# A change to a kernel

A Trainium2 kernel in Tile. Each change is traced through the code before it is run; then its result is given, and at the end why.

## The inputs

From the reference program:

~~~python
D_MODEL = 1024
BATCH = 1
SEQ = 1024
DEPTH = 1
MEM_LEN = 256
RET_HEADS = 4
RET_HEAD_DIM = 128
RET_WIDTH = RET_HEADS * RET_HEAD_DIM
DIFF_HEADS = 4
DIFF_HALF_DIM = 64
DIFF_V_DIM = 2 * DIFF_HALF_DIM
DIFF_WIDTH = DIFF_HEADS * DIFF_V_DIM
MIX_WIDTH = RET_WIDTH + DIFF_WIDTH
IN_COLS = 4 * RET_WIDTH + 3 * DIFF_WIDTH
MEM_HEADS = 4
MEM_HEAD_DIM = D_MODEL // MEM_HEADS
D_FF = 2816
CHUNK = 128
Q_BLOCK = 128
EPS = 1e-6
NEG_BIG = -1e30
kernel_name = "hybrid_retention_diffattn_macaron"
_drawn_inputs = setup_inputs
def setup_inputs(seed: int = 0) -> dict:
    key = jax.random.key(seed)
    ks = iter(jax.random.split(key, 40))
    def dense(fan_in, fan_out):
        return jax.random.normal(next(ks), (DEPTH, fan_in, fan_out), jnp.float32) * fan_in ** -0.5
    def gain(n):
        return 1.0 + 0.02 * jax.random.normal(next(ks), (DEPTH, n), jnp.float32)
    def small(n):
        return 0.1 * jax.random.normal(next(ks), (DEPTH, n), jnp.float32)
    return {
        "x": jax.random.normal(next(ks), (BATCH, SEQ, D_MODEL), jnp.float32),
        "mem": jax.random.normal(next(ks), (BATCH, MEM_LEN, D_MODEL), jnp.float32),
        "norm_ffn1": gain(D_MODEL),
        "ffn1_w1": dense(D_MODEL, D_FF),
        "ffn1_w3": dense(D_MODEL, D_FF),
        "ffn1_w2": dense(D_FF, D_MODEL),
        "norm_mix": gain(D_MODEL),
        "w_in": dense(D_MODEL, IN_COLS),
        "ret_norm": gain(RET_HEAD_DIM),
        "diff_q_norm": gain(DIFF_HALF_DIM),
        "diff_k_norm": gain(DIFF_HALF_DIM),
        "lambda_q1": small(DIFF_HALF_DIM),
        "lambda_k1": small(DIFF_HALF_DIM),
        "lambda_q2": small(DIFF_HALF_DIM),
        "lambda_k2": small(DIFF_HALF_DIM),
        "diff_norm": gain(DIFF_V_DIM),
        "w_out": dense(MIX_WIDTH, D_MODEL),
        "norm_mem_q": gain(D_MODEL),
        "norm_mem_kv": gain(D_MODEL),
        "mem_w_q": dense(D_MODEL, D_MODEL),
        "mem_w_kv": dense(D_MODEL, 2 * D_MODEL),
        "mem_q_norm": gain(MEM_HEAD_DIM),
        "mem_k_norm": gain(MEM_HEAD_DIM),
        "mem_w_o": dense(D_MODEL, D_MODEL),
        "norm_ffn2": gain(D_MODEL),
        "ffn2_w1": dense(D_MODEL, D_FF),
        "ffn2_w3": dense(D_MODEL, D_FF),
        "ffn2_w2": dense(D_FF, D_MODEL),
        "norm_out": gain(D_MODEL),
    }
def setup_inputs(seed=0):
    import zlib
    import numpy as np
    out = dict(_drawn_inputs(seed))
    spreads = {}
    factors = {'norm_ffn1': 5.005,
     'ret_norm': 7.787,
     'diff_q_norm': 5.885,
     'diff_k_norm': 5.821,
     'lambda_k2': 3.257,
     'diff_norm': 6.088,
     'norm_mem_q': 8.0,
     'norm_mem_kv': 8.0,
     'mem_q_norm': 8.0,
     'mem_k_norm': 8.0,
     'norm_ffn2': 8.0,
     'norm_out': 2.736}
    for name, (base, spread) in spreads.items():
        noise = np.random.default_rng([zlib.crc32(name.encode()), seed]).standard_normal(out[name].shape)
        drawn = base * np.exp(spread * noise) if base else spread * noise
        out[name] = __import__('jax').numpy.asarray(drawn.astype(out[name].dtype))
    for name, factor in factors.items():
        out[name] = (out[name] * factor).astype(out[name].dtype)
    return out
~~~

## The kernel

This version passes the check below. Parts that the changes do not touch are left out, as marked.

~~~python
from contextlib import ExitStack
from itertools import chain
import math
import numpy as np
import concourse.bass as bass
import concourse.tile as tile
from concourse import bacc, mybir
from concourse.bass_utils import run_bass_kernel_spmd
from concourse.masks import make_identity
F32 = mybir.dt.float32
F32R = mybir.dt.float32r
# ... lines 12 to 17 stand in the diff
H = 512
NK = 8
M = 256
NF = 22
CF = 2
EPS = 1e-6
LAM_INIT = 0.2
G_FFN1, G_MIX, G_MEMQ, G_MEMKV, G_FFN2, G_OUT = 0, 8, 16, 24, 32, 40
G_RET, G_DQ0, G_DQ1, G_DK, G_DN, G_MQ, G_MK = 48, 49, 50, 51, 52, 53, 55
G_N = 57
U_W13, U_W2A = 0, 44
U_FFN = 66
U_IN = 66
U_OUT = U_IN + 28
U_KV = U_OUT + 8
U_Q = U_KV + 16
U_O = U_Q + 8
U_F2 = U_O + 8
U_N = U_F2 + U_FFN
class Layer:
    def __init__(self, ctx, tc, x, mem, wts, gains, lam, ret_c, alibi, out):
        self.tc, self.nc = tc, tc.nc
        self.x_in, self.mem_in, self.wts, self.alibi, self.out = x, mem, wts, alibi, out
        self.const = ctx.enter_context(tc.tile_pool(name="const", bufs=1))
        self.wr = ctx.enter_context(tc.tile_pool(name="wr", bufs=3))
        self.wp = ctx.enter_context(tc.tile_pool(name="wp", bufs=12))
        self.ap = ctx.enter_context(tc.tile_pool(name="ap", bufs=32))
        self.tp = ctx.enter_context(tc.tile_pool(name="tp", bufs=6))
        self.sp = ctx.enter_context(tc.tile_pool(name="sp", bufs=4))
        self.dp = ctx.enter_context(tc.tile_pool(name="dp", bufs=1, space=bass.MemoryType.DRAM))
        self.pm = ctx.enter_context(tc.tile_pool(name="pm", bufs=4, space=bass.MemoryType.PSUM))
# ... lines 49 to 65 stand in the diff
        return self.pl.tile(list(shape), F32, name="big", tag="big")
    def consts(self, gains, lam, ret_c):
        nc, c = self.nc, self.const
# ... lines 69 to 77 stand in the diff
        make_identity(nc, self.ident)
        self.bd = c.tile([P, P], F32, name="bd")
        nc.vector.memset(self.bd, 0.0)
        nc.vector.memset(self.bd[0:64, 0:64], 1.0)
        nc.vector.memset(self.bd[64:128, 64:128], 1.0)
        self.lnb = c.tile([P, 1], F32, name="lnb")
        nc.vector.memset(self.lnb, -20.0 * math.log(2.0))
        pr = self.t([P, 2, 64])
        nc.vector.tensor_tensor(pr, lt[:, 0:4:2], lt[:, 1:4:2], op=ALU.mult)
# ... lines 87 to 103 stand in the diff
    def split(self, full, hi, lo):
        self.nc.scalar.copy(hi, full)
        self.flip ^= 1
        eng = self.nc.vector if self.flip else self.nc.gpsimd
        eng.tensor_tensor(lo, full, hi.bitcast(F32), op=ALU.subtract)
    def mm3(self, ps, w, x, start, stop):
        mm = self.nc.tensor.matmul
        mm(ps, w[0], x[0], start=start, stop=False)
        mm(ps, w[0], x[1], start=False, stop=False)
        mm(ps, w[1], x[0], start=False, stop=stop)
    def rstd(self, ps, n, out):
# ... lines 115 to 139 stand in the diff
        acc = None
        for x in xs:
            sq = self.a(x.shape)
            nc.scalar.activation(sq, x, AF.Square)
            if acc is None:
                acc = sq
# ... lines 146 to 165 stand in the diff
        xn = []
        for h in range(2):
            xn.append(self.scaled(self.x[h], gain))
            acc = self.squares(self.x[h])
            self.late[h] = (acc, r[:, h], None if rt is None else rt[:, 4 * h:4 * h + 4])
        return xn, r
    def due(self, h):
        if self.late[h] is not None:
# ... lines 174 to 238 stand in the diff
            for j in range(2):
                w = self.weight(U_KV + 2 * hd + j)
                ps = self.mm_ps([P, M])
                self.proj(ps, w, mn)
                if acc is not None:
                    self.stats(acc, r0, rt)
# ... lines 245 to 271 stand in the diff
            vd = self.dp.tile([P, 2, H], F32, name=f"vd{n}")
            nc.gpsimd.dma_start(out=vd, in_=vt)
            self.vd.append(vd)
    def feat(self, u, xn, evac):
        w = self.weight(u)
        for h in range(2):
            ps = self.mm_ps()
            self.proj(ps, w, xn[h])
            self.due(h)
            evac(h, ps)
            yield
    def tok(self, u, xn, evac):
        w = [self.weight(u), self.weight(u + 1)]
        for tb in range(0, 8, 2):
            ps = self.mm_ps([P, 2, 2, P])
# ... lines 287 to 293 stand in the diff
            evac(tb, ps)
            yield
    def ret_v(self, pair, xn, rt, v):
        nc = self.nc
        v += [self.a([P, 4, 2, P]) for _ in range(2)]
        def evac(tb, ps):
            m = self.sp.tile([P, 2, 2, 1], F32, name="mu", tag="mu")
            dst = v[tb // 4][:, tb % 4:tb % 4 + 2]
            for i in range(2):
                nc.scalar.activation(dst[:, i], ps[:, i], AF.Copy, scale=rt[:, tb + i:tb + i + 1])
            nc.vector.reduce_sum(m, dst, axis=AX.X)
            nc.vector.scalar_tensor_tensor(dst, m.broadcast_to([P, 2, 2, P]), -1.0 / P, dst, op0=ALU.mult, op1=ALU.add)
        yield from self.tok(U_IN + 12 + 2 * pair, xn, evac)
    def diff_v(self, pair, xn, rt, v):
        v += [self.a([P, 4, 2, P]) for _ in range(2)]
        def evac(tb, ps):
# ... lines 310 to 361 stand in the diff
        nc.scalar.copy(st[:, 0, ch[1]], kvp[:, 0, ch[0]])
        for c in range(1, 7):
            n = c + 1
            nc.vector.scalar_tensor_tensor(st[:, n // 4, ch[n]], st[:, c // 4, ch[c]], cd, kvp[:, c // 4, ch[c]],
                                           op0=ALU.mult, op1=ALU.add)
        yield
        o = self.a([P, 2, H])
        for h in range(2):
            op = self.mm_ps()
            for c in range(4 * h, 4 * h + 4):
                nc.tensor.matmul(op[:, ch[c]], v[c // 4][:, c % 4, par], sm[:, h, ch[c]], start=True, stop=c == 0)
# ... lines 373 to 410 stand in the diff
        W = (ib + 1) * P
        t0 = (7 - ib) * P
        mn, sums, rr = self.s(2), self.s(2), self.s(2)
        pr = []
        for m in range(2):
            ps = self.big_ps([P, T])
            for c in range(0, W, H):
                e = min(W, c + H)
                nc.tensor.matmul(ps[:, c:e], qqk[m][:, ib // 4, ib % 4 * P:ib % 4 * P + P], k[:, c:e],
                                 start=True, stop=True)
# ... lines 421 to 428 stand in the diff
        nc.gpsimd.tensor_scalar(pr[0][:, :W], pr[0][:, :W], rr[:, 0:1], 0.0, op0=ALU.mult, op1=ALU.add)
# ... lines 430 to 446 stand in the diff
            for c in range(0, W, H):
                e = min(W, c + H)
                ps = self.mm_ps()
# ... lines 450 to 455 stand in the diff
                nc.tensor.matmul(op[:, ib % 4 * P:ib % 4 * P + P], v[jb // 4][:, jb % 4, par], at[:, jb * P:jb * P + P],
                                 start=jb == 0, stop=jb == ib)
# ... lines 458 to 484 stand in the diff
        xd = self.spill_x("m")
# ... lines 486 to 507 stand in the diff
            for kp in range(4):
                d = self.dp.tile([P, 2, H], F32, name=f"x{tag}{h}{kp}")
                self.nc.gpsimd.dma_start(out=d, in_=self.x[h][kp])
                xd.append(d)
        return xd
    def load_x(self, xd):
        for h in range(2):
            for kp in range(4):
# ... lines 516 to 518 left out
    def out_proj(self, u, os):
        ws = [self.weight(u + j) for j in range(4)]
        for h in range(2):
            for kp in range(4):
                ps = self.big_ps()
                for d in range(2):
                    for j in range(4):
                        o = os[j]
                        self.mm3(ps[:, d], self.w_of(ws[j], 2 * kp + d), (o[0][:, h], o[1][:, h]), j == 0, j == 3)
                x = self.x[h][kp]
                self.nc.vector.tensor_tensor(x, ps, x, op=ALU.add)
                yield
    def cross(self):
        xn, r = self.norm_x(G_MEMQ)
# ... lines 533 to 544 stand in the diff
        sq = [self.a([P, 2, H]) for _ in range(2)]
        for j in range(2):
            def evac(h, ps):
# ... lines 548 to 561 stand in the diff
        for i in range(2):
            t0 = (2 * tp + i) % 4 * P
            for j in range(2):
                nc.tensor.matmul(ps[:, i], q[j][:, tp // 2, t0:t0 + P], kt[:, j], start=j == 0, stop=j == 1)
        mx, sums = self.s(2), self.s(2)
        nc.vector.reduce_max(mx, ps, axis=AX.X)
# ... lines 568 to 591 stand in the diff
                ptp = self.big_ps()
            for i in range(2):
                t0 = (2 * tp + i) % 4 * P
                for m in range(2):
                    nc.tensor.transpose(ptp[:, m, t0:t0 + P], p[:, i, m * P:m * P + P], self.ident)
            if tp % 2:
                for m in range(2):
# ... lines 599 to 637 stand in the diff
def _tokens(w, cols):
    k, n = w.shape
    kb = 1024 // cols
    return (w.reshape(k // P // kb, kb, P, n // cols, cols).transpose(3, 0, 2, 1, 4)
            .reshape(n // cols * (k // P // kb), P, 1024))
def _rows(w):
    return w.reshape(w.shape[0] // P, P, w.shape[1])
def _shape_constants():
# ... lines 646 to 652 left out
    alibi = np.zeros((4, P, T), np.float32)
# ... lines 654 to 656 left out
        alibi[h] = np.where(dist >= 0, -slope * dist * 8, np.float32(-8e30))
    return ret, alibi
def kernel(**inputs):
# ... lines 660 to 662 left out
    def ffn(n):
        w13 = np.stack([_columns(w[f"{n}_w1"]), _columns(w[f"{n}_w3"])], 1).reshape(2 * NF, P, D)
        return [w13, _rows(w[f"{n}_w2"])]
# ... lines 666 to 671 left out
    wts = np.ascontiguousarray(np.concatenate(units, 0))
# ... lines 673 to 675 left out
    dq, dk = inp["diff_q_norm"][0], inp["diff_k_norm"][0]
# ... lines 677 to 680 left out
    lam = np.stack([inp[n][0] for n in ("lambda_q1", "lambda_k1", "lambda_q2", "lambda_k2")])
    ret_c, alibi = _shape_constants()
# ... lines 683 to 694 left out
~~~

## The check

Each version is built for the chip and then run in the instruction-level simulator with its race detector on. The run must end, and the outputs must be finite and agree with the reference within bounds. A version can fail by a data race, a semaphore race, a deadlock, NaN or inf, wrong values, a read of memory that it has not written, or a refusal by the build. The simulator fills memory that was never written with NaN and refuses most reads of bytes that still belong to an earlier tile. Tile gives a tile its slot at its first write; tiles of one tag take their slots in the order in which the code first writes them, while other ready work may be reordered; a deadlock over slots is found when the kernel is built.

## Change 1, to the kernel above

~~~diff
--- before.py
+++ after.py
@@ -12,6 +12,8 @@
 AF = mybir.ActivationFunctionType
 ALU = mybir.AluOpType
 AX = mybir.AxisListType
+TABLES = {AF.Silu: "silu_and_others", AF.Exp: "natural_log_exp_and_others"}
+ISSUE_ORDER = mybir.DependencyInfo(mybir.DependencyClass.NoSync, mybir.DependencyReason.DATA)
 P = 128
 T = 1024
 D = 1024
@@ -49,17 +51,16 @@
         self.pl = ctx.enter_context(tc.tile_pool(name="pl", bufs=2, space=bass.MemoryType.PSUM))
         self.flip = 0
         self.late = [None, None]
+        self.table, self.table_load, self.table_users = None, None, []
         self.consts(gains, lam, ret_c)
     def a(self, shape, dtype=F32):
-        return self.ap.tile(shape, dtype, name="a", tag="a")
+        return self.ap.tile(list(shape), dtype, name="a", tag="a")
     def w(self, shape, dtype=F32):
-        return self.wp.tile(shape, dtype, name="w", tag="w")
+        return self.wp.tile(list(shape), dtype, name="w", tag="w")
     def t(self, shape=(P, H), dtype=F32):
         return self.tp.tile(list(shape), dtype, name="t", tag="t")
     def s(self, n):
         return self.sp.tile([P, n], F32, name=f"s{n}", tag=f"s{n}")
-    def s8(self, shape):
-        return self.sp.tile(list(shape), F32, name="s8", tag="s8")
     def mm_ps(self, shape=(P, H)):
         return self.pm.tile(list(shape), F32, name="mm", tag="mm")
     def big_ps(self, shape=(P, 2, H)):
@@ -69,9 +70,9 @@
         self.g = c.tile([P, G_N], F32, name="gains")
         nc.scalar.dma_start(out=self.g, in_=gains)
         self.retc = c.tile([P, 9, P], F32, name="retc")
-        nc.scalar.dma_start(out=self.retc, in_=ret_c)
+        nc.gpsimd.dma_start(out=self.retc, in_=ret_c)
         lt = self.t([P, 4, 64])
-        nc.scalar.dma_start(out=lt, in_=lam)
+        nc.gpsimd.dma_start(out=lt, in_=lam)
         self.ones = c.tile([P, P], F32, name="ones")
         nc.vector.memset(self.ones, 1.0)
         self.ident = c.tile([P, P], F32, name="ident")
@@ -87,17 +88,29 @@
         ls = c.tile([P, 2], F32, name="lam_s")
         nc.vector.reduce_sum(ls, pr, axis=AX.X)
         le = c.tile([P, 2], F32, name="lam_e")
-        nc.scalar.activation(le, ls, AF.Exp)
+        self.act(le, ls, AF.Exp)
         self.sgn = c.tile([P, 2], F32, name="sgn")
         nc.vector.memset(self.sgn[:, 0:1], 1.0)
         nc.vector.scalar_tensor_tensor(self.sgn[:, 1:2], le[:, 1:2], -LAM_INIT, le[:, 0:1],
                                        op0=ALU.add, op1=ALU.subtract)
         nc.vector.tensor_scalar(self.g[:, G_DN:G_DN + 1], self.g[:, G_DN:G_DN + 1],
                                 1.0 - LAM_INIT, 0.0, op0=ALU.mult, op1=ALU.add)
+    def after(self, ins, others):
+        for o in others:
+            self.tc.add_manual_dep(ins.ins, o.ins.name, ISSUE_ORDER, reason="activation tables")
+    def act(self, out, in_, func, **kw):
+        kind = AF.Silu if func == AF.Silu else AF.Exp
+        users = self.table_users
+        if kind != self.table:
+            load = self.nc.scalar.preload_act_table_set(TABLES[kind])
+            self.after(load, users)
+            self.table, self.table_load, self.table_users = kind, load, []
+        ins = self.nc.scalar.activation(out, in_, func, **kw)
+        self.after(ins, [self.table_load])
+        self.table_users.append(ins)
     def weight(self, u):
-        nc = self.nc
         raw = self.wr.tile([P, 1024], F32, name="raw", tag="raw")
-        nc.sync.dma_start(out=raw, in_=self.wts[u])
+        self.nc.sync.dma_start(out=raw, in_=self.wts[u])
         hi, lo = self.w([P, 1024], F32R), self.w([P, 1024], F32R)
         self.split(raw, hi, lo)
         return hi, lo
@@ -115,25 +128,26 @@
         nc = self.nc
         w = list(ps.shape)
         size = int(np.prod(w[1:]))
-        mk = self.a if size > H else self.t if size > 8 else self.s8
-        v, l = mk(w), mk(w)
+        v, l = (self.s(size)[:, :] if size <= 8 else self.t(w) if size <= H else self.w(w) for _ in range(2))
         nc.vector.tensor_scalar(v, ps, 1.0 / n, EPS, op0=ALU.mult, op1=ALU.add)
-        nc.scalar.activation(l, v, AF.Ln, scale=2.0 ** -40)
-        nc.scalar.activation(out, l, AF.Exp, scale=-0.5, bias=self.lnb)
+        self.act(l, v, AF.Ln, scale=2.0 ** -40)
+        self.act(out, l, AF.Exp, scale=-0.5, bias=self.lnb)
         nc.scalar.activation(l, out, AF.Square)
         nc.vector.scalar_tensor_tensor(v, l, -0.5, v, op0=ALU.mult, op1=ALU.mult)
         nc.vector.scalar_tensor_tensor(out, v, 1.5, out, op0=ALU.add, op1=ALU.mult)
+    def gain(self, i):
+        return self.g[:, i:i + 1]
     def scaled(self, xs, gain):
         nc = self.nc
         got = []
-        for kp, x in enumerate(xs):
+        for x in xs:
             hi, lo = self.a(x.shape, F32R), self.a(x.shape, F32R)
-            for j in range(2):
-                gcol = self.g[:, gain + 2 * kp + j:gain + 2 * kp + j + 1]
-                nc.scalar.activation(hi[:, j], x[:, j], AF.Copy, scale=gcol)
-                nc.vector.scalar_tensor_tensor(lo[:, j], x[:, j], gcol, hi[:, j].bitcast(F32),
+            for j in range(x.shape[1]):
+                g = self.gain(gain + len(got))
+                nc.scalar.activation(hi[:, j], x[:, j], AF.Copy, scale=g)
+                nc.vector.scalar_tensor_tensor(lo[:, j], x[:, j], g, hi[:, j].bitcast(F32),
                                                op0=ALU.mult, op1=ALU.subtract)
-            got.append((hi, lo))
+                got.append((hi[:, j], lo[:, j]))
         return got
     def squares(self, xs):
         nc = self.nc
@@ -146,20 +160,21 @@
             else:
                 nc.vector.tensor_tensor(acc, acc, sq, op=ALU.add)
         return acc
+    def sums(self, ps, acc):
+        n = acc.shape[1]
+        for j in range(n):
+            self.nc.tensor.matmul(ps, self.ones, acc[:, j], start=j == 0, stop=j == n - 1)
     def stats(self, acc, r, rt=None):
-        nc = self.nc
-        width = acc.shape[2]
+        _, n, width = acc.shape
         ps = self.mm_ps([P, width])
-        for j in range(2):
-            nc.tensor.matmul(ps, self.ones, acc[:, j], start=j == 0, stop=j == 1)
+        self.sums(ps, acc)
         self.rstd(ps, D, r)
         if rt is not None:
-            n = width // P
-            ps = self.mm_ps([P, n])
-            for t in range(n):
-                for j in range(2):
-                    nc.tensor.matmul(ps[:, t:t + 1], acc[:, j, t * P:t * P + P], self.ones[:, 0:1],
-                                     start=j == 0, stop=j == 1)
+            ps = self.mm_ps([P, width // P])
+            for t in range(width // P):
+                for j in range(n):
+                    self.nc.tensor.matmul(ps[:, t:t + 1], acc[:, j, t * P:t * P + P], self.ones[:, 0:1],
+                                          start=j == 0, stop=j == n - 1)
             self.rstd(ps, D, rt)
     def norm_x(self, gain, rt=None):
         r = self.a([P, 2, H])
@@ -174,65 +189,73 @@
             self.stats(*self.late[h])
             self.late[h] = None
     @staticmethod
-    def k_of(xn, k):
-        return xn[k // 2][0][:, k % 2], xn[k // 2][1][:, k % 2]
-    @staticmethod
     def w_of(w, k, n=P):
         return w[0][:, k * n:(k + 1) * n], w[1][:, k * n:(k + 1) * n]
     def proj(self, ps, w, xn):
         for k in range(NK):
-            self.mm3(ps, self.w_of(w, k), self.k_of(xn, k), k == 0, k == NK - 1)
+            self.mm3(ps, self.w_of(w, k), xn[k], k == 0, k == NK - 1)
     def ffn(self, base, gain):
         nc = self.nc
         xn, r = self.norm_x(gain)
         prev = None
-        for c in range(NF // CF + 1):
-            gs = [None, None]
-            if c < NF // CF:
+        for c in range(NF // CF):
+            gs = [[self.a([P, CF, H], F32R) for _ in range(2)] for _ in range(2)]
+            for j in range(CF):
+                f = c * CF + j
+                w1, w3 = self.weight(base + U_W13 + 2 * f), self.weight(base + U_W13 + 2 * f + 1)
                 for h in range(2):
-                    gs[h] = (self.a([P, CF, H], F32R), self.a([P, CF, H], F32R))
-                for j in range(CF):
-                    f = c * CF + j
-                    w1, w3 = self.weight(base + U_W13 + 2 * f), self.weight(base + U_W13 + 2 * f + 1)
-                    for h in range(2):
-                        pa, pb = self.mm_ps(), self.mm_ps()
-                        self.proj(pa, w1, xn[h])
-                        self.proj(pb, w3, xn[h])
-                        self.due(h)
-                        u, g = self.t(), self.t()
-                        nc.vector.tensor_tensor(u, pa, r[:, h], op=ALU.mult)
-                        nc.scalar.activation(u, u, AF.Silu)
-                        nc.vector.tensor_tensor(g, pb, r[:, h], op=ALU.mult)
-                        nc.gpsimd.tensor_tensor(g, g, u, op=ALU.mult)
-                        self.split(g, gs[h][0][:, j], gs[h][1][:, j])
-                    if j == 0 and prev is not None:
-                        self.down(base, c - 1, prev)
-                prev = gs
-            else:
-                self.down(base, c - 1, prev)
-    def down(self, base, c, gs):
+                    pa, pb = self.mm_ps(), self.mm_ps()
+                    self.proj(pa, w1, xn[h])
+                    self.proj(pb, w3, xn[h])
+                    self.due(h)
+                    u, g = self.t(), self.t()
+                    nc.vector.tensor_tensor(u, pa, r[:, h], op=ALU.mult)
+                    self.act(u, u, AF.Silu)
+                    nc.vector.tensor_tensor(g, pb, r[:, h], op=ALU.mult)
+                    nc.gpsimd.tensor_tensor(g, g, u, op=ALU.mult)
+                    self.split(g, gs[h][0][:, j], gs[h][1][:, j])
+                if j == 0 and prev is not None:
+                    for _ in self.down(base, c - 1, prev):
+                        pass
+            prev = gs
+        return base, NF // CF - 1, prev
+    def down(self, base, c, gs, pieces=((0, 0, H), (1, 0, H))):
         w2 = [self.weight(base + U_W2A + c * CF + j) for j in range(CF)]
-        for h in range(2):
+        for h, t0, t1 in pieces:
             for kp in range(4):
-                ps = self.big_ps()
+                ps = self.big_ps()[:, :, :t1 - t0]
                 for d in range(2):
                     for j in range(CF):
-                        g = (gs[h][0][:, j], gs[h][1][:, j])
+                        g = [v[:, j, t0:t1] for v in gs[h]]
                         self.mm3(ps[:, d], self.w_of(w2[j], 2 * kp + d), g, j == 0, j == CF - 1)
-                x = self.x[h][kp]
+                x = self.x[h][kp][:, :, t0:t1]
                 self.nc.vector.scalar_tensor_tensor(x, ps, 0.5, x, op0=ALU.mult, op1=ALU.add)
-    def mem_kv(self):
-        nc = self.nc
+            yield h, t0, t1
+    def load_mem(self):
         mem = []
-        for kp in range(4):
-            m = self.a([P, 2, M])
-            nc.sync.dma_start(out=m, in_=self.mem_in[2 * kp * P:(2 * kp + 2) * P, :].rearrange("(j p) t -> p j t", p=P))
+        for q in range(2):
+            m = self.a([P, 4, M])
+            self.nc.scalar.dma_start(out=m, in_=self.mem_in[4 * q * P:4 * (q + 1) * P, :].rearrange("(j p) t -> p j t", p=P))
             mem.append(m)
+        return mem
+    def mem_kv(self, mem):
+        nc = self.nc
         mn = self.scaled(mem, G_MEMKV)
         r0 = self.t([P, M])
         rt = self.sp.tile([P, 2], F32, name="mrt", tag="mrt")
         acc = self.squares(mem)
         self.kd, self.vd = [], []
+        heads = []
+        def finish(kt, sq):
+            ps = self.mm_ps([P, M])
+            self.sums(ps, sq)
+            r = self.t([P, M])
+            self.rstd(ps, M, r)
+            for j in range(2):
+                nc.vector.scalar_tensor_tensor(kt[:, j], kt[:, j], self.gain(G_MK + j), r, op0=ALU.mult, op1=ALU.mult)
+            kd = self.dp.tile([P, 2, M], F32, name=f"kd{len(self.kd)}")
+            nc.gpsimd.dma_start(out=kd, in_=kt)
+            self.kd.append(kd)
         for hd in range(4):
             kt = self.a([P, 2, M])
             sq = self.t([P, 2, M])
@@ -245,27 +268,20 @@
                     acc = None
                 nc.vector.tensor_tensor(kt[:, j], ps, r0, op=ALU.mult)
                 nc.scalar.activation(sq[:, j], kt[:, j], AF.Square)
-            ps = self.mm_ps([P, M])
-            for j in range(2):
-                nc.tensor.matmul(ps, self.ones, sq[:, j], start=j == 0, stop=j == 1)
-            r = self.t([P, M])
-            self.rstd(ps, M, r)
-            for j in range(2):
-                nc.vector.scalar_tensor_tensor(kt[:, j], kt[:, j], self.g[:, G_MK + j:G_MK + j + 1], r,
-                                               op0=ALU.mult, op1=ALU.mult)
-            kd = self.dp.tile([P, 2, M], F32, name=f"kd{hd}")
-            nc.gpsimd.dma_start(out=kd, in_=kt)
-            self.kd.append(kd)
+            heads.append((kt, sq))
+            if hd:
+                finish(*heads[hd - 1])
         for n in range(2):
             ps = [self.mm_ps(), self.mm_ps()]
             for kp in range(4):
                 w = self.weight(U_KV + 8 + 4 * n + kp)
                 for j in range(2):
                     k = 2 * kp + j
-                    wk = self.w_of(w, j, H)
                     for mt in range(2):
-                        xk = [v[:, mt * P:(mt + 1) * P] for v in self.k_of(mn, k)]
-                        self.mm3(ps[mt], xk, wk, k == 0, k == NK - 1)
+                        xk = [v[:, mt * P:(mt + 1) * P] for v in mn[k]]
+                        self.mm3(ps[mt], xk, self.w_of(w, j, H), k == 0, k == NK - 1)
+                if n == 0 and kp == 0:
+                    finish(*heads[3])
             vt = self.a([P, 2, H])
             for mt in range(2):
                 nc.scalar.activation(vt[:, mt], ps[mt], AF.Copy, scale=rt[:, mt:mt + 1])
@@ -287,7 +303,7 @@
             for i in range(2):
                 t0 = (tb + i) % 4 * P
                 for k in range(NK):
-                    xk = [v[:, t0:t0 + P] for v in self.k_of(xn[tb // 4], k)]
+                    xk = [v[:, t0:t0 + P] for v in xn[tb // 4][k]]
                     self.mm3(ps[:, i].rearrange("p a b -> p (a b)"), xk,
                              self.w_of(w[k // 4], k % 4, 256), k == 0, k == NK - 1)
             self.due(tb // 4)
@@ -310,52 +326,43 @@
             for i in range(2):
                 self.nc.scalar.activation(v[tb // 4][:, tb % 4 + i], ps[:, i], AF.Copy, scale=rt[:, tb + i:tb + i + 1])
         yield from self.tok(U_IN + 24 + 2 * pair, xn, evac)
-    def store_o(self, i, o):
-        od = self.dp.tile([P, 2, H], F32, name=f"od{i}")
-        self.nc.gpsimd.dma_start(out=od, in_=o)
-        self.od[i] = od
     def ret_proj(self, hd, xn, r, qks):
         nc = self.nc
         q, k, sg = (self.a([P, 2, H]) for _ in range(3))
         qks += [q, k, sg]
         def decay(dst, c):
             rc = self.a([P, 2, H])
-            self.due(0)
-            self.due(1)
             nc.gpsimd.tensor_tensor(rc.rearrange("p h (c i) -> p (h c) i", i=P),
                                     r.rearrange("p h (c i) -> p (h c) i", i=P),
                                     c.unsqueeze(1).broadcast_to([P, 8, P]), op=ALU.mult)
             return lambda h, ps: nc.vector.tensor_tensor(dst[:, h], ps, rc[:, h], op=ALU.mult)
-        def gate(h, ps):
-            nc.vector.tensor_tensor(sg[:, h], ps, r[:, h], op=ALU.mult)
-            nc.scalar.activation(sg[:, h], sg[:, h], AF.Silu)
         yield from self.feat(U_IN + hd, xn, decay(q, self.retc[:, hd]))
         yield from self.feat(U_IN + 4 + hd, xn, decay(k, self.retc[:, 4 + hd]))
-        yield from self.feat(U_IN + 8 + hd, xn, gate)
-    def ret_attn(self, hd, qks, v):
+        yield from self.feat(U_IN + 8 + hd, xn,
+                             lambda h, ps: nc.vector.tensor_tensor(sg[:, h], ps, r[:, h], op=ALU.mult))
+    def ret_attn(self, hd, qks, v, done):
         nc = self.nc
         q, k, sg = qks
         cd = float(np.exp(np.float32(np.log1p(-2.0 ** (-5.0 - hd))) * np.float32(P)))
         par = hd % 2
-        mask = self.retc[:, 8]
         ch = [slice(c % 4 * P, c % 4 * P + P) for c in range(8)]
         kt = self.a([P, 2, H])
-        kv_sb = self.a([P, 2, H])
-        sm = self.a([P, 2, H])
-        st = self.a([P, 2, H])
         for h in range(2):
             ps = self.mm_ps()
             for c in range(4 * h, 4 * h + 4):
                 nc.tensor.transpose(ps[:, ch[c]], k[:, h, ch[c]], self.ident)
             nc.scalar.activation(kt[:, h], ps, AF.Copy, scale=cd)
         yield
+        sm = self.a([P, 2, H])
         scp = self.big_ps()
         for c in range(8):
             nc.tensor.matmul(scp[:, c // 4, ch[c]], k[:, c // 4, ch[c]], q[:, c // 4, ch[c]], start=True, stop=True)
         nc.vector.tensor_tensor(sm.rearrange("p h (c i) -> p (h c) i", i=P),
                                 scp.rearrange("p h (c i) -> p (h c) i", i=P),
-                                mask.unsqueeze(1).broadcast_to([P, 8, P]), op=ALU.mult)
+                                self.retc[:, 8].unsqueeze(1).broadcast_to([P, 8, P]), op=ALU.mult)
+        self.act(sg, sg, AF.Silu)
         yield
+        st = self.a([P, 2, H])
         kvp = self.big_ps()
         for c in range(7):
             nc.tensor.matmul(kvp[:, c // 4, ch[c]], kt[:, c // 4, ch[c]], v[c // 4][:, c % 4, par], start=True, stop=True)
@@ -373,38 +380,41 @@
                 if c:
                     nc.tensor.matmul(op[:, ch[c]], st[:, h, ch[c]], q[:, h, ch[c]], start=False, stop=True)
             nc.vector.tensor_copy(o[:, h], op)
-        yield
-        yield from self.head_norm(o, G_RET, hd, sg)
-    def head_norm(self, o, gain, i, gate=None):
-        nc = self.nc
-        sq, r = (self.a([P, 2, H]) for _ in range(2))
+            yield
+        yield from self.head_norm(o, G_RET, lambda: done(hd, o), sg)
+    def head_norm(self, o, gain, done, gate=None):
+        nc = self.nc
+        sq = self.a([P, 2, H])
         nc.scalar.activation(sq, o, AF.Square)
         yield
         ps = self.big_ps()
         for h in range(2):
             nc.tensor.matmul(ps[:, h], self.ones, sq[:, h], start=True, stop=True)
-        self.rstd(ps, P, r)
-        nc.vector.scalar_tensor_tensor(o, o, self.g[:, gain:gain + 1], r, op0=ALU.mult, op1=ALU.mult)
+        self.rstd(ps, P, sq)
+        nc.vector.scalar_tensor_tensor(o, o, self.gain(gain), sq, op0=ALU.mult, op1=ALU.mult)
         if gate is not None:
-            nc.vector.tensor_tensor(o, o, gate, op=ALU.mult)
-        self.store_o(i, o)
+            nc.gpsimd.tensor_tensor(o, o, gate, op=ALU.mult)
+        done()
         yield
     def diff_proj(self, hd, xn, r, qqk):
         nc = self.nc
         q0, q1, k = (self.a([P, 2, H]) for _ in range(3))
         qqk += [q0, q1, k]
-        for u, dst, outs in ((U_IN + 16 + hd, q0, ((q1, G_DQ1), (q0, G_DQ0))), (U_IN + 20 + hd, k, ((k, G_DK),))):
+        for u, dst, outs in ((U_IN + 20 + hd, k, ((k, G_DK),)), (U_IN + 16 + hd, q0, ((q1, G_DQ1), (q0, G_DQ0)))):
             sq = self.a([P, 2, H])
             def evac(h, ps):
                 nc.vector.tensor_tensor(dst[:, h], ps, r[:, h], op=ALU.mult)
                 nc.scalar.activation(sq[:, h], dst[:, h], AF.Square)
             yield from self.feat(u, xn, evac)
-            ps = self.big_ps()
-            for h in range(2):
-                nc.tensor.matmul(ps[:, h], self.bd, sq[:, h], start=True, stop=True)
-            self.rstd(ps, 64, sq)
-            for o, g in outs:
-                nc.vector.scalar_tensor_tensor(o, dst, self.g[:, g:g + 1], sq, op0=ALU.mult, op1=ALU.mult)
+            self.later.append(lambda dst=dst, outs=outs, sq=sq: self.qk_norm(dst, outs, sq))
+        yield
+    def qk_norm(self, dst, outs, sq):
+        ps = self.big_ps()
+        for h in range(2):
+            self.nc.tensor.matmul(ps[:, h], self.bd, sq[:, h], start=True, stop=True)
+        self.rstd(ps, 64, sq)
+        for o, g in outs:
+            self.nc.vector.scalar_tensor_tensor(o, dst, self.gain(g), sq, op0=ALU.mult, op1=ALU.mult)
     def diff_soft(self, qqk, bias, ib):
         nc = self.nc
         k = qqk[2].rearrange("p h t -> p (h t)")
@@ -421,8 +431,7 @@
             p = self.w([P, T])
             nc.vector.tensor_tensor_reduce(out=p[:, :W], in0=ps[:, :W], in1=bias[:, t0:t0 + W], scale=-0.125,
                                            scalar=3.0e38, op0=ALU.add, op1=ALU.min, accum_out=mn[:, m:m + 1])
-            nc.scalar.activation(p[:, :W], p[:, :W], AF.Exp, scale=-1.0, bias=mn[:, m:m + 1],
-                                 accum_out=sums[:, m:m + 1])
+            self.act(p[:, :W], p[:, :W], AF.Exp, scale=-1.0, bias=mn[:, m:m + 1], accum_out=sums[:, m:m + 1])
             pr.append(p)
         nc.vector.reciprocal(rr, sums)
         nc.vector.tensor_tensor(rr, rr, self.sgn, op=ALU.mult)
@@ -430,17 +439,20 @@
         nc.vector.scalar_tensor_tensor(pr[0][:, :W], pr[1][:, :W], rr[:, 1:2], pr[0][:, :W],
                                        op0=ALU.mult, op1=ALU.add)
         return pr[0]
-    def diff_attn(self, hd, qqk, v):
+    def diff_attn(self, hd, qqk, v, nxt, done):
         nc = self.nc
         par = hd % 2
-        bias = self.a([P, T])
-        nc.gpsimd.dma_start(out=bias, in_=self.alibi[hd])
         o = self.a([P, 2, H])
-        p = self.diff_soft(qqk, bias, 0)
-        yield
         op = None
+        if hd == 0:
+            self.first = self.diff_first(hd, qqk)
+            yield
+        bias, p = self.first
         for ib in range(8):
-            pn = self.diff_soft(qqk, bias, ib + 1) if ib < 7 else None
+            if ib < 7:
+                pn = self.diff_soft(qqk, bias, ib + 1)
+            elif nxt is not None:
+                self.first = self.diff_first(hd + 1, nxt)
             yield
             W = (ib + 1) * P
             at = self.w([P, T])
@@ -450,6 +462,7 @@
                 for j in range(c, e, P):
                     nc.tensor.transpose(ps[:, j - c:j - c + P], p[:, j:j + P], self.ident)
                 nc.scalar.copy(at[:, c:e], ps[:, :e - c])
+            yield
             if ib % 4 == 0:
                 op = self.mm_ps()
             for jb in range(ib + 1):
@@ -458,27 +471,46 @@
             if ib % 4 == 3:
                 nc.vector.tensor_copy(o[:, ib // 4], op)
             p = pn
-            yield
-        yield from self.head_norm(o, G_DN, 4 + hd)
-    @staticmethod
-    def weave(main, fill, every=1):
-        n = 0
-        for _ in main:
-            n += 1
-            if n % every == 0:
+        yield
+        self.later_gen = self.head_norm(o, G_DN, lambda: done(4 + hd, o))
+    def diff_first(self, hd, qqk):
+        bias = self.a([P, T])
+        self.nc.gpsimd.dma_start(out=bias, in_=self.alibi[hd])
+        return bias, self.diff_soft(qqk, bias, 0)
+    def weave(self, main, fill, steps):
+        main, fill = list(main), list(fill)
+        fill = chain(*fill)
+        due = 0.0
+        n_fill = steps[1]
+        for _ in chain(*main):
+            due += n_fill / steps[0]
+            while due >= 1.0:
+                due -= 1.0
                 next(fill, None)
+                if self.later:
+                    self.later.pop(0)()
+            if self.later_gen is not None and next(self.later_gen, self) is self:
+                self.later_gen = None
         for _ in fill:
-            pass
+            if self.later:
+                self.later.pop(0)()
+        while self.later:
+            self.later.pop(0)()
+    def store_o(self, i, o):
+        od = self.dp.tile([P, 2, H], F32, name=f"od{i}")
+        self.nc.gpsimd.dma_start(out=od, in_=o)
+        self.od[i] = od
     def load_o(self, rows):
-        nc = self.nc
         os = []
         for i in rows:
             o = self.a([P, 2, H])
-            nc.sync.dma_start(out=o, in_=self.od[i])
-            hi, lo = self.a([P, 2, H], F32R), self.a([P, 2, H], F32R)
-            self.split(o, hi, lo)
-            os.append((hi, lo))
+            self.nc.gpsimd.dma_start(out=o, in_=self.od[i])
+            os.append(self.split_o(o))
         return os
+    def split_o(self, o):
+        hi, lo = self.a(o.shape, F32R), self.a(o.shape, F32R)
+        self.split(o, hi, lo)
+        return hi, lo
     def mixer(self):
         rt = self.sp.tile([P, 8], F32, name="rt", tag="rt")
         xn, r = self.norm_x(G_MIX, rt)
@@ -486,22 +518,27 @@
         self.od = {}
         rv, dv = [[], []], [[], []]
         dq, rq = [[] for _ in range(4)], [[] for _ in range(4)]
-        self.weave(self.diff_v(0, xn, rt, dv[0]), iter(()))
-        self.weave(self.diff_proj(0, xn, r, dq[0]), iter(()))
-        self.weave(self.diff_attn(0, dq[0], dv[0]),
-                   chain(self.diff_proj(1, xn, r, dq[1]), self.diff_v(1, xn, rt, dv[1])), 2)
-        self.weave(self.diff_attn(1, dq[1], dv[0]),
-                   chain(self.diff_proj(2, xn, r, dq[2]), self.ret_v(0, xn, rt, rv[0])), 2)
-        self.weave(self.diff_attn(2, dq[2], dv[1]),
-                   chain(self.diff_proj(3, xn, r, dq[3]), self.ret_proj(0, xn, r, rq[0])), 2)
-        self.weave(self.diff_attn(3, dq[3], dv[1]),
-                   chain(self.ret_proj(1, xn, r, rq[1]), self.ret_v(1, xn, rt, rv[1])), 2)
-        self.weave(self.ret_attn(0, rq[0], rv[0]), self.ret_proj(2, xn, r, rq[2]))
-        self.weave(self.ret_attn(1, rq[1], rv[0]), self.ret_proj(3, xn, r, rq[3]))
+        self.weave([self.diff_proj(0, xn, r, dq[0]), self.diff_v(0, xn, rt, dv[0])], [iter(range(9))], (9, 9))
+        fills = [
+            [self.diff_proj(1, xn, r, dq[1]), self.diff_v(1, xn, rt, dv[1])],
+            [self.diff_proj(2, xn, r, dq[2]), self.ret_v(0, xn, rt, rv[0])],
+            [self.diff_proj(3, xn, r, dq[3]), self.ret_proj(0, xn, r, rq[0])],
+            [self.ret_proj(1, xn, r, rq[1]), self.ret_v(1, xn, rt, rv[1])],
+        ]
+        for hd, n in zip(range(4), (9, 9, 11, 10)):
+            self.weave([self.diff_attn(hd, dq[hd], dv[hd // 2], dq[hd + 1] if hd < 3 else None, self.store_o)],
+                       fills[hd], (17, n))
+        self.weave([self.ret_attn(0, rq[0], rv[0], self.store_o)], [self.ret_proj(2, xn, r, rq[2])], (7, 6))
+        self.weave([self.ret_attn(1, rq[1], rv[0], self.store_o)], [self.ret_proj(3, xn, r, rq[3])], (7, 6))
+        os = [None] * 4
+        def keep(i, o):
+            os[i] = self.split_o(o)
+        da = self.load_o(range(4, 8))
+        os[:2] = self.load_o(range(2))
         self.load_x(xd)
-        os = self.load_o(range(4, 8))
-        self.weave(chain(self.ret_attn(2, rq[2], rv[1]), self.ret_attn(3, rq[3], rv[1])), self.out_proj(U_OUT + 4, os))
-        self.weave(self.out_proj(U_OUT, self.load_o(range(4))), iter(()))
+        last = self.ret_attn(2, rq[2], rv[1], keep), self.ret_attn(3, rq[3], rv[1], keep)
+        self.weave([(None for _ in zip(*last))], [self.out_proj(U_OUT + 4, da)], (7, 7))
+        self.weave([self.out_proj(U_OUT, os)], [], (1, 0))
     def spill_x(self, tag):
         xd = []
         for h in range(2):
@@ -533,12 +570,13 @@
         xd = self.spill_x("c")
         q = [[] for _ in range(4)]
         os = [[] for _ in range(4)]
-        self.weave(self.cross_q(0, xn, r, q[0]), iter(()))
-        for hd in range(3):
-            self.weave(self.cross_head(hd, q[hd], os[hd]), self.cross_q(hd + 1, xn, r, q[hd + 1]), 2)
+        self.weave([self.cross_q(0, xn, r, q[0]), self.cross_q(1, xn, r, q[1])], [iter(range(9))], (9, 9))
+        for hd in range(2):
+            self.weave([self.cross_head(hd, q, os[hd])], [self.cross_q(hd + 2, xn, r, q[hd + 2])], (10, 5))
         self.load_x(xd)
-        self.weave(self.cross_head(3, q[3], os[3]), self.out_proj(U_O, os[0] + os[1]))
-        self.weave(self.out_proj(U_O + 4, os[2] + os[3]), iter(()))
+        self.weave([self.cross_head(2, q, os[2]), self.cross_head(3, q, os[3])],
+                   [self.out_proj(U_O, os[0] + os[1])], (18, 8))
+        self.weave([self.out_proj(U_O + 4, os[2] + os[3])], [], (1, 0))
     def cross_q(self, hd, xn, r, q):
         nc = self.nc
         q += [self.a([P, 2, H]) for _ in range(2)]
@@ -548,14 +586,15 @@
                 nc.vector.tensor_tensor(q[j][:, h], ps, r[:, h], op=ALU.mult)
                 nc.scalar.activation(sq[j][:, h], q[j][:, h], AF.Square)
             yield from self.feat(U_Q + 2 * hd + j, xn, evac)
-        ps = self.big_ps()
-        for h in range(2):
+        def norm():
+            ps = self.big_ps()
+            for h in range(2):
+                for j in range(2):
+                    nc.tensor.matmul(ps[:, h], self.ones, sq[j][:, h], start=j == 0, stop=j == 1)
+            self.rstd(ps, M, sq[0])
             for j in range(2):
-                nc.tensor.matmul(ps[:, h], self.ones, sq[j][:, h], start=j == 0, stop=j == 1)
-        self.rstd(ps, M, sq[0])
-        for j in range(2):
-            nc.vector.scalar_tensor_tensor(q[j], q[j], self.g[:, G_MQ + j:G_MQ + j + 1], sq[0],
-                                           op0=ALU.mult, op1=ALU.mult)
+                nc.vector.scalar_tensor_tensor(q[j], q[j], self.gain(G_MQ + j), sq[0], op0=ALU.mult, op1=ALU.mult)
+        self.later.append(norm)
     def cross_soft(self, q, kt, tp):
         nc = self.nc
         ps = self.mm_ps([P, 2, M])
@@ -568,24 +607,30 @@
         nc.vector.tensor_scalar(mx, mx, -0.0625, 0.0, op0=ALU.mult, op1=ALU.add)
         p = self.t([P, 2, M])
         for i in range(2):
-            nc.scalar.activation(p[:, i], ps[:, i], AF.Exp, scale=0.0625, bias=mx[:, i:i + 1],
-                                 accum_out=sums[:, i:i + 1])
+            self.act(p[:, i], ps[:, i], AF.Exp, scale=0.0625, bias=mx[:, i:i + 1], accum_out=sums[:, i:i + 1])
         nc.vector.reciprocal(sums, sums)
         nc.vector.tensor_tensor(p, p, sums.unsqueeze(2).broadcast_to([P, 2, M]), op=ALU.mult)
         return p
-    def cross_head(self, hd, q, os):
-        nc = self.nc
-        kt = self.t([P, 2, M])
-        nc.gpsimd.dma_start(out=kt, in_=self.kd[hd])
-        vt = self.t([P, 2, M])
-        nc.gpsimd.dma_start(out=vt, in_=self.vd[hd // 2][:, :, hd % 2 * M:hd % 2 * M + M])
+    def cross_first(self, hd, q):
+        kt, vt = self.w([P, 2, M]), self.w([P, 2, M])
+        self.nc.gpsimd.dma_start(out=kt, in_=self.kd[hd])
+        self.nc.gpsimd.dma_start(out=vt, in_=self.vd[hd // 2][:, :, hd % 2 * M:hd % 2 * M + M])
+        return kt, vt, self.cross_soft(q, kt, 0)
+    def cross_head(self, hd, qs, os):
+        nc = self.nc
+        q = qs[hd]
         pt = [self.a([P, 2, H]) for _ in range(2)]
         os += [(self.a([P, 2, H], F32R), self.a([P, 2, H], F32R)) for _ in range(2)]
-        p = self.cross_soft(q, kt, 0)
-        yield
+        if hd == 0:
+            self.first = self.cross_first(0, q)
+            yield
+        kt, vt, p = self.first
         ptp = None
         for tp in range(4):
-            pn = self.cross_soft(q, kt, tp + 1) if tp < 3 else None
+            if tp < 3:
+                pn = self.cross_soft(q, kt, tp + 1)
+            elif hd < 3:
+                self.first = self.cross_first(hd + 1, qs[hd + 1])
             yield
             h = tp // 2
             if tp % 2 == 0:
@@ -599,39 +644,45 @@
                     nc.scalar.copy(pt[m][:, h], ptp[:, m])
             p = pn
             yield
-        for h in range(2):
-            for e in range(2):
-                hi, lo = os[e]
-                ps = self.mm_ps()
-                for m in range(2):
-                    nc.tensor.matmul(ps, vt[:, m, e * P:e * P + P], pt[m][:, h], start=m == 0, stop=m == 1)
-                nc.scalar.copy(hi[:, h], ps)
-                nc.vector.tensor_tensor(lo[:, h], ps, hi[:, h].bitcast(F32), op=ALU.subtract)
-            yield
+            if tp % 2:
+                for e in range(2):
+                    hi, lo = os[e]
+                    ps = self.mm_ps()
+                    for m in range(2):
+                        nc.tensor.matmul(ps, vt[:, m, e * P:e * P + P], pt[m][:, h], start=m == 0, stop=m == 1)
+                    nc.scalar.copy(hi[:, h], ps)
+                    nc.vector.tensor_tensor(lo[:, h], ps, hi[:, h].bitcast(F32), op=ALU.subtract)
     def run(self):
         nc = self.nc
-        self.mem_kv()
+        self.later, self.later_gen = [], None
+        mem = self.load_mem()
         self.x = [[], []]
         for h in range(2):
             for kp in range(4):
                 x = self.a([P, 2, H])
-                nc.scalar.dma_start(out=x, in_=self.x_in[2 * kp * P:(2 * kp + 2) * P, h * H:(h + 1) * H]
+                nc.gpsimd.dma_start(out=x, in_=self.x_in[2 * kp * P:(2 * kp + 2) * P, h * H:(h + 1) * H]
                                     .rearrange("(j p) t -> p j t", p=P))
                 self.x[h].append(x)
-        self.ffn(0, G_FFN1)
+        self.mem_kv(mem)
+        for _ in self.down(*self.ffn(0, G_FFN1)):
+            pass
         self.mixer()
         self.cross()
-        self.ffn(U_F2, G_FFN2)
-        for h in range(2):
-            r = self.t()
-            self.stats(self.squares(self.x[h]), r)
-            for kp in range(4):
-                y = self.a([P, 2, H])
-                for j in range(2):
-                    gcol = self.g[:, G_OUT + 2 * kp + j:G_OUT + 2 * kp + j + 1]
-                    nc.vector.scalar_tensor_tensor(y[:, j], self.x[h][kp][:, j], gcol, r, op0=ALU.mult, op1=ALU.mult)
-                nc.sync.dma_start(out=self.out[2 * kp * P:(2 * kp + 2) * P, h * H:(h + 1) * H]
-                                  .rearrange("(j p) t -> p j t", p=P), in_=y)
+        for h, t0, t1 in self.down(*self.ffn(U_F2, G_FFN2), ((0, 0, H), (1, 0, M), (1, M, H))):
+            self.finish(h, t0, t1)
+    def finish(self, h, t0, t1):
+        nc = self.nc
+        xs = [x[:, :, t0:t1] for x in self.x[h]]
+        r = self.t([P, t1 - t0])
+        self.stats(self.squares(xs), r)
+        for kp in range(4):
+            y = self.a([P, 2, t1 - t0])
+            for j in range(2):
+                eng = nc.vector
+                eng.scalar_tensor_tensor(y[:, j], xs[kp][:, j], self.gain(G_OUT + 2 * kp + j), r,
+                                         op0=ALU.mult, op1=ALU.mult)
+            nc.sync.dma_start(out=self.out[2 * kp * P:(2 * kp + 2) * P, h * H + t0:h * H + t1]
+                              .rearrange("(j p) t -> p j t", p=P), in_=y)
 def _columns(w):
     k, n = w.shape
     return w.reshape(k // P, P, n // P, P).transpose(2, 1, 0, 3).reshape(n // P, P, k)
~~~

### Trace

1. The hunks, in order.
   - `TABLES`, `ISSUE_ORDER`, `after` and `act`: explicit table loads, plus order edges among ACT instructions.
   - `a`, `w`: `list(shape)`. `s8` is dropped.
   - `retc` and `lt` are loaded on gpsimd.
   - `rstd`: scratch comes from tags `s{n}`, `t` or `w` instead of `s8`, `t` or `a`.
   - `scaled` returns one (hi, lo) pair per k. `k_of` is gone, and `stats` takes any n.
   - `ffn` returns its last chunk. `down` becomes a generator over column pieces.
   - `load_mem`/`mem_kv`: two [P,4,M] tiles, and head norms one head late.
   - `diff_proj`, `cross_q`: norms deferred to `self.later`. `diff_attn`, `cross_head`: the next head's first softmax starts early.
   - `weave` is paced by `steps`. The mixer zips the last two retention heads. `finish` writes the output by piece.

2. Indices of `scaled`. For `mem`, x.shape[1] = 4. `gain + len(got)` runs 0..3 on the first tile and 4..7 on the second, and `got` has 8 pairs. For x it runs 2 per tile, 8 in all. `proj` takes `xn[k]`, `tok` takes `xn[tb // 4][k]`, and mem_kv takes `mn[k]`. `stats` on mem has n = 4, width 256, and two columns for `mrt`. All of these agree.

3. `rstd` scratch. Sizes 2 and 4 give tags s2 and s4 (4 slots, two used). Sizes 256 and 512 give `t`, and 1024 gives `w`, a [P,2,H] tile of 4 KiB like every `w` tile. In `head_norm` and `qk_norm`, `out` is `sq`, which the matmuls read first; Tile orders that write after them.

4. Tag `t` (6 slots) in mem_kv. At `finish(*heads[hd - 1])` the live tiles are r0, sq(hd-1), sq(hd), v, l, r = 6. sq(hd-1) is released by its sums, and v, l, r before the next finish. It fits exactly.

5. Can the ACT edges close a cycle? `self.after(load, users)` puts a load behind all users of the old table, and every user behind its load, all in code order. ffn at c=0 goes Exp (due 0), Silu, Exp (due 1), Silu. Each needs only earlier code. Square and Copy bypass `act`; the Trainium skill's ScalarE page says that cheap functions ride in every set, naming copy though not square. No backward edge is created.

6. Tag `a` (32 slots) in ffn: x 8, xn 16, r 1, gs 4, prev 4 = 33 while `down(c - 1)` is still to come. The last `lo` waits, but `down` writes no `a` tile and needs only prev, x and weights, so it runs and frees prev. The old text had the same 33; what closes the question is that `down` has no dependence on that `lo`.

7. Tag `a` in the mixer. After the spill, xn 16 + r = 17.
   - Head 1: 17 + dq1 3 + dv0 2 + dv1 2 + bias 1 = 25, then dq2 3, o 1, rv0 2 = 31.
   - Head 2: fill j falls at step ceil(17j/11): 2,4,5,7,8,10,11,13. By step 13 `diff_soft(…, 7)` has been written, which frees dq2 and bias. At step 11 it is 29 + rc + q = 31.
   - Head 3: 17 + dq3 3 + dv1 2 + rv0 2 + rq0 3 + bias 1 + rq1 3 + o 1 = 32. At step 12 fill 7 begins `ret_v(1)`, whose first v tile is the 33rd.

8. Does that 33rd tile deadlock? The next code is `diff_soft` for block 7, whose matmuls read dq3. It needs two `w` tiles (4 held by tok, current p, `at`: under 12), big PSUM and s2. No `a` slot and no result of v is needed. It runs, dq3 and bias are freed, and v gets a slot. The blocked evacuation holds one of 4 `mm` banks, and `op` another. Closed.

9. ret_attn(0): 17 + rv 4 + rq0 3 + rq1 3 = 27, with o3, kt, sq, sm = 31. Fill 1 adds rc and q, while rq0's k has had its last readers in the scores: 32. The second `later_gen` step of head 3's norm follows in the code and needs no `a` tile: only `w`, big PSUM and Exp behind the Silu of `sg`, which is ready. It frees sq and o3. Closed.

10. Zipped heads 2 and 3: rv1 2, sg 2, q 2, sm 2, st 2, o 2, da 8, os 4, x 8 = 32. Exact, after kt and k are gone. Zip stops when the first generator ends; by then both `done()` calls have run, being before each seventh yield. `w`: out_proj holds 8, a norm 2.

11. Cross, head 1: 17 + q1 2 + q2 2 + os0 4 = 25. q3[0] and its sq make 27, pt 29, os1 33. The last `lo` waits for q1, freed by `cross_soft(q, kt, 3)`, which takes `mm`, `t` and s2 only. Then at step 6 q3[1] and its sq are first written after the last readers of xn[0], 8 tiles, so the count falls to 25. The h=1 projection can finish and release the rest of xn. The wait of the last `lo` is not circular. In the last weave `w` has 8 + vt2 + kt3 + vt3 = 11.

12. Are deferred norms executed before use? diff_proj(1)'s q norm is appended on fill 5 (step 10) and popped there; `diff_first(1, …)` comes before step 16. cross_q(0) is popped at step 5. cross_q(1) is popped through the ninth `fill` item. cross_q(2) and cross_q(3) are popped by `while self.later` at the end of their weaves. Their first readers come a weave later. `qk_norm` writes q1 before overwriting q0. `self.later` is set at the head of `run`.

13. `gate` Silu: `sg` is written by a ret_proj in an earlier weave, and the Silu precedes the gpsimd product, whose operands are all in SBUF. That respects the PSUM page's rule that GpSimd cannot touch PSUM.

14. Output pieces: (0,0,512), (1,0,256), (1,256,512). `big_ps()[:, :, :t1 - t0]` keeps d on separate banks, each matmul at most 512 columns. `finish` slices the same columns, and every output column is written once. PSUM: pm 4 banks + pl 2×2 = 8.

15. Unseen: the builder's handling of `preload_act_table_set`; nothing printed speaks against it. The riskiest new access is the 33rd `a` tile in head 3's `ret_v(1)`, closed by `diff_soft(qqk, bias, ib + 1)` at ib = 6 needing no `a` slot. No failure emerges from the printed lines; the forecast is a pass.

Verdict before the run: it passes the check (chance of passing: 77 in 100).

### Result

The version passed the check.

## Why change 1 passed

A near version deadlocked:

~~~text
DeadlockException: Deadlock detected!
Tile a_7431 (needed by I-7481, InstActivation from kernel.py::108) is waiting for a slot of tag 'a' (without tag= or offset=, a tile's tag is its name) of pool 'ap' (bufs=32); all of that tag's slots are held by a_5003, a_5004, a_5005, a_5010, a_5011, a_5016, a_5017, a_5022, a_5023, a_5039, a_5040, a_5045, a_5046, a_5051, a_5052, a_5057, a_5058, a_5843, a_5844, a_6494, a_6495, a_6809, a_6834, a_6835, a_6836, a_7110, a_7111, a_7112, a_7313, a_7437, a_7477, a_7478.
[cut]
~~~

From that version to this one:

~~~diff
--- before.py
+++ after.py
@@ -129,5 +129,5 @@
         w = list(ps.shape)
         size = int(np.prod(w[1:]))
-        v, l = (self.s(size)[:, :] if size <= 8 else self.t(w) if size <= H else self.a(w) for _ in range(2))
+        v, l = (self.s(size)[:, :] if size <= 8 else self.t(w) if size <= H else self.w(w) for _ in range(2))
         nc.vector.tensor_scalar(v, ps, 1.0 / n, EPS, op0=ALU.mult, op1=ALU.add)
         self.act(l, v, AF.Ln, scale=2.0 ** -40)
@@ -385,5 +385,5 @@
     def head_norm(self, o, gain, done, gate=None):
         nc = self.nc
-        sq, r = (self.a([P, 2, H]) for _ in range(2))
+        sq = self.a([P, 2, H])
         nc.scalar.activation(sq, o, AF.Square)
         yield
@@ -391,6 +391,6 @@
         for h in range(2):
             nc.tensor.matmul(ps[:, h], self.ones, sq[:, h], start=True, stop=True)
-        self.rstd(ps, P, r)
-        nc.vector.scalar_tensor_tensor(o, o, self.gain(gain), r, op0=ALU.mult, op1=ALU.mult)
+        self.rstd(ps, P, sq)
+        nc.vector.scalar_tensor_tensor(o, o, self.gain(gain), sq, op0=ALU.mult, op1=ALU.mult)
         if gate is not None:
             nc.gpsimd.tensor_tensor(o, o, gate, op=ALU.mult)
~~~

The place the message points to is the delayed norm of head 2, run inside head 3's weave. Long-lived `a` tiles there are 17 (xn, r), `dv[1]` 2, `rv[0]` 2, `dq[3]` 3, `rq[0]` 3, bias 1, head 2's `o` 1: 29. The near version's list shows these 29, plus a_7437, a_7477 and a_7478.

Counting tiles and instructions in code order makes a_7437 ret_proj(1)'s `q`, the last two `v` and `l` of `rstd`, and I-7481 its Exp. So a_7431 is `r`, the output of `self.act(out, l, AF.Exp, ...)`. `v`, `l` and `o` cannot be released before that Exp, so the norm holds the slots it needs. Later blocks probably stall too, since head 3's `o` and ret_proj(1)'s `k` also need `a` slots while their results keep PSUM; the message does not show this.

Here `else self.w(w)` moves `v` and `l` to another tag, and `self.rstd(ps, P, sq)` writes into a tile already held. At that point 29 + `sq`, rc, `q` is 32, and the norm asks for no further slot. The rule, all slots of a tag held while neither the waiter's own inputs nor any other holder can be released before it, comes from the message and the code.

On a chip. No chip run of this version is shown, and a pass in the simulator leaves that open.

The trace in hindsight. The forecast was right. Step 9 came nearest: the norm needs "no `a` tile: only `w`, big PSUM and Exp". It applied this to head 3's norm in ret_attn(0); the near version stuck one norm earlier, in head 3's weave, a moment no step counted. Step 3 noted the move to `w` without its importance.

Step 3 is false in "like every `w` tile": `cross_first` makes `kt` and `vt` as `self.w([P, 2, M])`, which is 2 KiB; a tag's slots are sized to its largest tile, so nothing follows from it.

Step 15 names `ret_v(1)` as riskiest; the near message points to the norm instead. The pass settles the slot waits of steps 6, 8, 10 and 11 for the build, and step 15's doubt about `preload_act_table_set`.

To carry over. When a norm is delayed into the next head's weave, count the tag's live tiles at the moment it runs, and check that its scratch and output need no more slots than are free, or can still be freed, in a tag that its own inputs help to fill.
